# A change to a kernel

A Trainium2 kernel in Tile. Each change is traced through the code before it is run; then its result is given, and at the end why.

## The inputs

From the reference program:

~~~python
D_MODEL = 1024
BATCH = 1
SEQ = 256
DEPTH = 1
A_HEADS = 8
A_HEAD_DIM = 64
A_WIDTH = A_HEADS * A_HEAD_DIM
MOBA_BLOCK = 256
MOBA_TOPK = 3
MOBA_Q_CHUNK = 32
B_HEADS = 8
B_NOPE = 64
B_ROPE = 32
B_V = 64
B_WIDTH = B_HEADS * B_V
Q_LORA = 256
KV_LORA = 128
MLA_Q_BLOCK = 128
PEER_HEADS = 8
PEER_NKEYS = 128
PEER_EXPERTS = PEER_NKEYS * PEER_NKEYS
PEER_HALF = 128
PEER_QDIM = 2 * PEER_HALF
PEER_TOPK = 16
PEER_TOKEN_CHUNK = 128
ROPE_THETA = 10000.0
RMS_EPS = 1e-6
IN_WIDTHS = (A_WIDTH, A_WIDTH, A_WIDTH, Q_LORA, KV_LORA, B_ROPE, D_MODEL, D_MODEL)
IN_TOTAL = 3 * A_WIDTH + Q_LORA + KV_LORA + B_ROPE + 2 * D_MODEL
kernel_name = "hybrid_moba_mla_peer_block"
_drawn_inputs = setup_inputs
def setup_inputs(seed: int = 0) -> dict:
    key = jax.random.key(seed)
    ks = jax.random.split(key, 20)
    f32 = jnp.float32
    L = DEPTH
    def nrm(k, shape, scale):
        return jax.random.normal(k, shape, f32) * scale
    def gain(k, shape):
        return 1.0 + 0.02 * jax.random.normal(k, shape, f32)
    x = jax.random.normal(ks[0], (BATCH, SEQ, D_MODEL), f32)
    positions = jnp.broadcast_to(jnp.arange(SEQ, dtype=jnp.int32), (BATCH, SEQ))
    return {
        "x": x,
        "positions": positions,
        "mix_norm_g": gain(ks[1], (L, D_MODEL)),
        "w_in": nrm(ks[2], (L, D_MODEL, IN_TOTAL), D_MODEL ** -0.5),
        "q_norm_g": gain(ks[3], (L, Q_LORA)),
        "w_q_up": nrm(ks[4], (L, Q_LORA, B_HEADS * (B_NOPE + B_ROPE)), Q_LORA ** -0.5),
        "kv_norm_g": gain(ks[5], (L, KV_LORA)),
        "w_kv_up": nrm(ks[6], (L, KV_LORA, B_HEADS * (B_NOPE + B_V)), KV_LORA ** -0.5),
        "w_branch_a": nrm(ks[7], (L, A_WIDTH, D_MODEL), A_WIDTH ** -0.5),
        "w_branch_b": nrm(ks[8], (L, B_WIDTH, D_MODEL), B_WIDTH ** -0.5),
        "w_out": nrm(ks[9], (L, D_MODEL, D_MODEL), D_MODEL ** -0.5),
        "ffn_norm_g": gain(ks[10], (L, D_MODEL)),
        "w_peer_query": nrm(ks[11], (L, D_MODEL, PEER_HEADS * PEER_QDIM), D_MODEL ** -0.5),
        "peer_sub_keys_1": nrm(ks[12], (L, PEER_HEADS, PEER_NKEYS, PEER_HALF), PEER_HALF ** -0.5),
        "peer_sub_keys_2": nrm(ks[13], (L, PEER_HEADS, PEER_NKEYS, PEER_HALF), PEER_HALF ** -0.5),
        "peer_expert_u": nrm(ks[14], (L, PEER_EXPERTS, D_MODEL), D_MODEL ** -0.5),
        "peer_expert_v": nrm(ks[15], (L, PEER_EXPERTS, D_MODEL), (PEER_HEADS * PEER_TOPK) ** -0.5),
        "final_norm_g": gain(ks[16], (D_MODEL,)),
    }
def setup_inputs(seed=0):
    import zlib
    import numpy as np
    out = dict(_drawn_inputs(seed))
    spreads = {}
    factors = {'mix_norm_g': 8.0,
     'q_norm_g': 8.0,
     'kv_norm_g': 8.0,
     'ffn_norm_g': 45.906,
     'final_norm_g': 8.203}
    for name, (base, spread) in spreads.items():
        noise = np.random.default_rng([zlib.crc32(name.encode()), seed]).standard_normal(out[name].shape)
        drawn = base * np.exp(spread * noise) if base else spread * noise
        out[name] = __import__('jax').numpy.asarray(drawn.astype(out[name].dtype))
    for name, factor in factors.items():
        out[name] = (out[name] * factor).astype(out[name].dtype)
    return out
~~~

## The kernel

This version passes the check below.

~~~python
import math
from contextlib import ExitStack
import ml_dtypes
import numpy as np
import concourse.bass as bass
import concourse.tile as tile
from concourse import mybir
from concourse._compat import with_exitstack
F32 = mybir.dt.float32
F32R = mybir.dt.float32r
BF = mybir.dt.bfloat16
U32 = mybir.dt.uint32
I32 = mybir.dt.int32
AF = mybir.ActivationFunctionType
OP = mybir.AluOpType
AX = mybir.AxisListType
P = 128
T = 256
NT = 2
D = 1024
ND = 8
H = 8
EPS = 1e-6
NEG = -1.0e30
NA = 7
NCAND = 16 + 8 * NA + 8
CHUNKS = (416, 512, 512, 512, 512, 512, 512, 512)
SCALE_A = 1.0 / math.sqrt(64)
SCALE_B = 1.0 / math.sqrt(96)
NZ = 8
NB = 2
NP = 8
C_ID, C_FREQ, C_W = 0, 128, 176
B_ID, B_MASK, B_I16, B_IOTA, B_W = 0, 128, 384, 640, 1664
@with_exitstack
def block_kernel(ctx, tc, consts, constb, pos, x, g_mix, g_ffn, g_fin, w_in, g_q, w_qup, g_kv, w_kvup,
                 w_ba, w_bb, w_out, w_pq, keys, exp_u, exp_v, out):
    nc = tc.nc
    V, S, G, PE = nc.vector, nc.scalar, nc.gpsimd, nc.tensor
    ctx.enter_context(tc.manual_schedule())
    per = ctx.enter_context(tc.tile_pool(name="per", bufs=1))
    wp = ctx.enter_context(tc.tile_pool(name="wp", bufs=4))
    ps = ctx.enter_context(tc.tile_pool(name="ps", bufs=1, space=bass.MemoryType.PSUM))
    dram = ctx.enter_context(tc.tile_pool(name="dram", bufs=1, space=bass.MemoryType.DRAM))
    def acc():
        return ps.tile([P, 512], F32, name="acc", tag="acc", bufs=4)
    def sct():
        return ps.tile([P, 512], F32, name="sc", tag="sc", bufs=2)
    def trt():
        return ps.tile([P, 512], F32, name="tr", tag="tr", bufs=2)
    units = []
    def add(ap, w):
        units.append((ap, w))
        return len(units) - 1
    def flat_units(t, off, n, w):
        return [add(t[:, off + u * w: off + (u + 1) * w], w) for u in range(n)]
    def chunk_units(c):
        return flat_units(w_in, sum(CHUNKS[:c]) * 8, 4, 2 * CHUNKS[c])
    U_C = {c: chunk_units(c) for c in range(3)}
    U_QUP = flat_units(w_qup, 0, 2, 768)
    U_KVUP = flat_units(w_kvup, 0, 1, 1024)
    for c in range(3, 8):
        U_C[c] = chunk_units(c)
    U_BA = [flat_units(w_ba, 2048 * hf, 2, 1024) for hf in range(2)]
    U_BB = [flat_units(w_bb, 2048 * hf, 2, 1024) for hf in range(2)]
    U_OUT = {}
    for dq in range(2):
        for hf in range(2):
            for u in range(2):
                k = 4 * hf + 2 * dq + u
                U_OUT[hf, 2 * dq + u] = add(w_out[:, 1024 * k:1024 * (k + 1)], 1024)
    U_Q, U_U, U_V = {}, {}, {}
    def add_q(h):
        for c in range(2 * h, 2 * h + 2):
            units.append((w_pq[c * P:(c + 1) * P, :], 1024))
            U_Q[c] = len(units) - 1
    def add_u(j):
        units.append((exp_u[j], 1024))
        U_U[j] = len(units) - 1
    for h in range(H):
        add_q(h)
    for j in range(P):
        add_u(j)
    for j in range(P):
        units.append((exp_v[:, j, :], 1024))
        U_V[j] = len(units) - 1
    lo_eng = {i: True for c in range(4, 8) for i in U_C[c]}
    lo_eng.update({i: True for hf in range(2) for i in U_BA[hf]})
    lo_eng.update({U_Q[i]: True for i in range(16)})
    lo_eng.update({U_U[j]: True for j in range(NP)})
    raw, split = {}, {}
    state = {"dma": 0, "split": 0, "end": len(units)}
    def emit_dma():
        i = state["dma"]
        if i >= state["end"]:
            return
        ap, w = units[i]
        raw[i] = wp.tile([P, 1024], F32, name="raw")
        nc.sync.dma_start(raw[i][:, :w], ap)
        state["dma"] += 1
    def emit_split(later=None):
        i = state["split"]
        if i >= state["end"]:
            return
        while state["dma"] <= min(i + 3, state["end"] - 1):
            emit_dma()
        ap, w = units[i]
        r = raw.pop(i)
        hi = wp.tile([P, 1024], F32R, name="hi")
        lo = wp.tile([P, 1024], F32R, name="lo")
        S.activation(hi[:, :w], r[:, :w], AF.Copy)
        e = G if lo_eng.get(i) else V
        def lower():
            e.tensor_tensor(lo[:, :w], r[:, :w], hi[:, :w].bitcast(F32), op=OP.subtract)
        if later is None:
            lower()
        else:
            later.append(lower)
        split[i] = (hi, lo)
        state["split"] += 1
    def wget(i, ahead=2):
        while state["split"] <= min(i + ahead, state["end"] - 1):
            emit_split()
        return split.pop(i)
    def mm3(o, sh, sl, mh, ml, start, stop):
        PE.matmul(o, sh, mh, start=start, stop=False)
        PE.matmul(o, sh, ml, start=False, stop=False)
        PE.matmul(o, sl, mh, start=False, stop=stop)
    ident = per.tile([P, P], F32, name="ident")
    c16 = per.tile([P, B_IOTA - B_I16], BF, name="c16")
    i16b = c16.rearrange("p (a k) -> p a k", a=16)
    iota = per.tile([P, P, NB], BF, name="iota")
    small = per.tile([P, 64], F32, name="small")
    nc.gpsimd.memset(small[:, 63:64], -0.5)
    h2 = per.tile([P, ND, 2, T], F32R, name="h2")
    h2h, h2l = h2[:, :, 0], h2[:, :, 1]
    x2d = dram.tile([T, D], F32, name="x2d")
    gd = dram.tile([P * P * P, 1], F32, name="gd")
    gld = dram.tile([P, P, P], F32, name="gld")
    p1 = ExitStack()
    pb = p1.enter_context(tc.tile_pool(name="pb", bufs=1))
    def n4(name):
        return pb.tile([P, 1024], F32, name=name, tag="n4", bufs=8)
    def t8(name):
        return pb.tile([P, 8, T], F32R, name=name, tag="t8", bufs=4)
    zero = pb.tile([P, 512], F32, name="zero")
    nc.gpsimd.memset(zero, 0.0)
    ones = pb.tile([P, P], F32, name="ones")
    nc.gpsimd.memset(ones, 1.0)
    xt = [n4("x0"), n4("x1")]
    gr, g0 = n4("gr"), n4("g0")
    V.memset(gr, 0.0)
    nc.scalar.dma_start(g0[0:1, :], g_mix)
    nc.scalar.dma_start(ident, consts[:, C_ID:C_ID + P])
    freq = pb.tile([P, 48], F32, name="freq")
    nc.scalar.dma_start(freq, consts[:, C_FREQ:C_FREQ + 48])
    for hf in range(2):
        cs = slice(hf * 512, (hf + 1) * 512)
        for t in range(NT):
            nc.sync.dma_start(xt[t][:, cs], x[t * P:(t + 1) * P, cs])
        for _ in range(2):
            emit_dma()
    zb = zero.bitcast(BF)
    def idle(n):
        o = sct()
        for _ in range(n):
            PE.matmul(o, zb[:, :P], zb[:, :512], start=True, stop=True)
    idle(5)
    gbp = [acc(), acc()]
    def spread(hf):
        cs = slice(hf * 512, (hf + 1) * 512)
        PE.matmul(gbp[hf], ones, gr[:, cs], start=True, stop=True)
    V.tensor_copy(gr[0:1, :512], g0[0:1, :512])
    V.tensor_copy(gr[0:1, 512:], g0[0:1, 512:])
    spread(0)
    idle(2)
    posi = pb.tile([P, 16], I32, name="posi")[:, :NT]
    nc.gpsimd.dma_start(posi, pos)
    gqb = pb.tile([P, 384], F32, name="gqb")
    cb = pb.tile([P, B_I16], BF, name="cb")
    identb = cb[:, B_ID:B_ID + P]
    maskb = cb[:, B_MASK:B_MASK + 2 * P]
    def late_constants():
        nc.gpsimd.dma_start(c16, constb[:, B_I16:B_IOTA])
        nc.gpsimd.dma_start(cb, constb[:, :B_I16])
    tok = small[:, 44:45]
    tokw = pb.tile([P, P], F32, name="tokw")
    zq = [0]
    def clear_gates():
        if zq[0] < NZ:
            w = P * P // NZ
            dst = gd[zq[0] * P * w:(zq[0] + 1) * P * w, :].rearrange("(p a c) o -> p a (c o)", p=P, c=512)
            nc.scalar.dma_start(dst, zero[:, None, :].to_broadcast([P, w // 512, 512]))
            zq[0] += 1
    def rsqrt_mean(ss, n):
        G.tensor_scalar(ss, ss, 1.0 / n, EPS, op0=OP.mult, op1=OP.add)
        G.tensor_tensor(ss, ss, small[:, 63:64], op=OP.pow)
    def quad_T(src, dh, dl, t, b0, nb=4, scale=None, ps_=trt, diag=None):
        tr = ps_()
        for b in range(nb):
            bs = slice(b * P, (b + 1) * P)
            if diag is None:
                PE.transpose(tr[:, bs], src[:, bs], ident)
            else:
                PE.matmul(tr[:, bs], src[:, bs], diag, start=True, stop=True)
        tv = tr[:, :nb * P].rearrange("p (b n) -> p b n", b=nb)
        dst = (slice(None), slice(b0, b0 + nb), slice(t * P, (t + 1) * P))
        if scale is None:
            S.activation(dh[dst], tv, AF.Copy)
            V.tensor_tensor(dl[dst], tv, dh[dst].bitcast(F32), op=OP.subtract)
        else:
            S.activation(dh[dst], tv, AF.Copy, scale=scale)
            V.scalar_tensor_tensor(dl[dst], tv, scale, dh[dst].bitcast(F32), op0=OP.mult, op1=OP.subtract)
    hTh, hTl = t8("hTh"), t8("hTl")
    xg = [n4("xg") for _ in range(NT)]
    def gain_mul(t, hf):
        cs = slice(hf * 512, (hf + 1) * 512)
        V.tensor_tensor(xg[t][:, cs], xt[t][:, cs], gbp[hf], op=OP.mult)
    def x_T(t, hf):
        quad_T(xg[t][:, hf * 512:(hf + 1) * 512], hTh, hTl, t, 4 * hf)
    rs1 = [small[:, t:t + 1] for t in range(NT)]
    def row_scales():
        for t in range(NT):
            junk = n4("junk")
            S.activation(junk, xt[t], AF.Square, accum_out=rs1[t])
            rsqrt_mean(rs1[t], D)
    nstep = [0]
    def step(ids, u, nd, w, th, tl, tiles, before=None, ahead=2):
        nstep[0] += 1
        if nstep[0] > 4 and nstep[0] % 4 == 0:
            clear_gates()
        hi, lo = wget(ids[u], ahead)
        for low in range(2):
            for t in range(NT):
                if before and not low:
                    before(t)
                sl = slice(t * P, (t + 1) * P)
                o = tiles[t][:, :w]
                for k in range(2):
                    db, ws = 2 * u + k, slice(k * w, (k + 1) * w)
                    if low:
                        PE.matmul(o, th[:, db, sl], lo[:, ws], start=False, stop=db == nd - 1)
                    else:
                        PE.matmul(o, th[:, db, sl], hi[:, ws], start=db == 0, stop=False)
                        PE.matmul(o, tl[:, db, sl], hi[:, ws], start=False, stop=False)
    def chunk(c, between=()):
        tiles = [acc(), acc()]
        for u in range(4):
            step(U_C[c], u, ND, CHUNKS[c], hTh, hTl, tiles)
            if u < len(between):
                between[u]()
        return tiles
    def first_chunk():
        tiles = [acc(), acc()]
        gain_mul(0, 0)
        gain_mul(1, 0)
        x_T(0, 0)
        emit_split()
        x_T(1, 0)
        spread(1)
        step(U_C[0], 0, ND, CHUNKS[0], hTh, hTl, tiles, ahead=1)
        gain_mul(0, 1)
        gain_mul(1, 1)
        emit_split()
        step(U_C[0], 1, ND, CHUNKS[0], hTh, hTl, tiles, ahead=0, before=lambda t: t and x_T(0, 1))
        x_T(1, 1)
        step(U_C[0], 2, ND, CHUNKS[0], hTh, hTl, tiles, ahead=1)
        nc.sync.dma_start(gqb[:, :256], g_q.to_broadcast([P, 256]))
        nc.sync.dma_start(gqb[:, 256:], g_kv.to_broadcast([P, 128]))
        step(U_C[0], 3, ND, CHUNKS[0], hTh, hTl, tiles)
        row_scales()
        late_constants()
        emit_split()
        return tiles
    def rope(dst, src, cs, sn, nh, half):
        tc_ = pb.tile([P, 512], F32, name="rc", tag="rc", bufs=2)
        ts_ = pb.tile([P, 512], F32, name="rs", tag="rs", bufs=2)
        w = nh * 2 * half
        sh = [P, nh, 2, half]
        s4 = src.rearrange("p h (z f) -> p h z f", z=2)
        V.tensor_tensor(tc_[:, :w].rearrange("p (h z f) -> p h z f", h=nh, z=2), s4,
                        cs[:, None, None, :].to_broadcast(sh), op=OP.mult)
        V.tensor_tensor(ts_[:, :w].rearrange("p (h z f) -> p h z f", h=nh, z=2), s4,
                        sn[:, None, None, :].to_broadcast(sh), op=OP.mult)
        c3 = tc_[:, :w].rearrange("p (h z) -> p h z", h=nh)
        s3 = ts_[:, :w].rearrange("p (h z) -> p h z", h=nh)
        G.tensor_tensor(dst[:, :, :half], c3[:, :, :half], s3[:, :, half:], op=OP.subtract)
        G.tensor_tensor(dst[:, :, half:], c3[:, :, half:], s3[:, :, :half], op=OP.add)
    posf = pb.tile([P, 32], F32, name="posf")[:, :NT]
    G.tensor_copy(posf, posi)
    ang = pb.tile([P, NT, 48], F32, name="ang")
    kk = pb.tile([P, NT, 48], F32, name="kk")
    kc = pb.tile([P, NT, 48], F32, name="kc")
    arg = pb.tile([P, 2, NT, 48], F32, name="arg")
    trig = pb.tile([P, 2, NT, 48], F32, name="trig")
    trs = pb.tile([P, 2, NT, 32], F32, name="trs")
    def token_numbers():
        V.scalar_tensor_tensor(tokw.rearrange("p (a k) -> p a k", a=8), i16b[:, :8], 16.0,
                               i16b.rearrange("p k a -> p a k")[:, :8], op0=OP.mult, op1=OP.add)
        V.tensor_copy(iota, tokw[:, :, None].to_broadcast([P, P, NB]))
        V.tensor_tensor(tokw, ident, tokw, op=OP.mult)
        V.tensor_reduce(tok, tokw, AX.X, OP.add)
    def angles():
        for t in range(NT):
            G.tensor_scalar(ang[:, t], freq, posf[:, t:t + 1], None, op0=OP.mult)
        MAGIC = 1.5 * 2.0 ** 23
        C1 = 6.28125
        C2 = float(np.float32(np.round((2 * math.pi - C1) * 2 ** 20) / 2 ** 20))
        C3 = 2 * math.pi - C1 - C2
        for w in range(2):
            G.tensor_scalar(kk, ang, 1.0 / (2 * math.pi), 0.25 if w == 0 else 0.0, op0=OP.mult, op1=OP.add)
            G.tensor_scalar(kk, kk, MAGIC, None, op0=OP.add)
            G.tensor_scalar(kk, kk, MAGIC, None, op0=OP.subtract)
            a = arg[:, w]
            for c, prev in ((C1, ang), (C2, a), (C3, a)):
                G.tensor_scalar(kc, kk, -c, None, op0=OP.mult)
                G.tensor_tensor(a, kc, prev, op=OP.add)
            if w == 0:
                G.tensor_scalar(a, a, math.pi / 2, None, op0=OP.add)
            G.tensor_scalar(a, a, 3.1415925, -3.1415925, op0=OP.min, op1=OP.max)
    def sines():
        S.activation(trig, arg, AF.Sin)
        for t in range(NT):
            V.tensor_scalar(trs[:, :, t], trig[:, :, t, :32], rs1[t], None, op0=OP.mult)
    angles()
    lat = first_chunk()
    sines()
    cTh = pb.tile([P, 3, T], F32R, name="cTh")
    cTl = pb.tile([P, 3, T], F32R, name="cTl")
    kpe = pb.tile([P, NT, 32], F32, name="kpe")
    cn = [n4("cn"), n4("cn")]
    def latent_sums(t):
        c = cn[t]
        S.activation(c[:, :416], lat[t][:, :416], AF.Copy, scale=rs1[t])
        for k, (a, b) in enumerate(((0, 256), (256, 384))):
            ss = small[:, 4 + 2 * t + k:5 + 2 * t + k]
            S.activation(c[:, 512 + a:512 + b], c[:, a:b], AF.Square, accum_out=ss)
            rsqrt_mean(ss, b - a)
    def latent_norm(t):
        c = cn[t]
        for k, (a, b) in enumerate(((0, 256), (256, 384))):
            ss = small[:, 4 + 2 * t + k:5 + 2 * t + k]
            V.scalar_tensor_tensor(c[:, 512 + a:512 + b], c[:, a:b], ss, gqb[:, a:b], op0=OP.mult, op1=OP.mult)
        rope(kpe[:, t:t + 1, :], c[:, None, 384:416], trig[:, 0, t, 32:48], trig[:, 1, t, 32:48], 1, 16)
    for t in range(NT):
        latent_sums(t)
    qk_n = [n4("qk"), n4("qk")]
    qaT = pb.tile([P, 4, T], F32, name="qaT", tag="t4", bufs=4)
    kaT = pb.tile([P, 4, T], F32, name="kaT", tag="t4", bufs=4)
    def qa_evac(tiles, which):
        for t in range(NT):
            rope(qk_n[t][:, which * 512:(which + 1) * 512].rearrange("p (h z) -> p h z", h=H),
                 tiles[t].rearrange("p (h z) -> p h z", h=H), trs[:, 0, t], trs[:, 1, t], H, 32)
    def qa_T(which, dst):
        for t in range(NT):
            tr = trt()
            for b in range(4):
                PE.transpose(tr[:, b * P:(b + 1) * P],
                             qk_n[t][:, which * 512 + b * P:which * 512 + (b + 1) * P], ident)
            S.activation(dst[:, :, t * P:(t + 1) * P], tr.rearrange("p (b n) -> p b n", b=4), AF.Copy)
    qps = chunk(1, (lambda: latent_norm(0), lambda: latent_norm(1)))
    qa_evac(qps, 0)
    for t in range(NT):
        quad_T(cn[t][:, 512:], cTh, cTl, t, 0, nb=3)
    kps = chunk(2, (token_numbers,))
    qa_evac(kps, 1)
    qa_T(0, qaT)
    qb_n = [n4("qb"), n4("qb")]
    kb_n = [n4("kb"), n4("kb")]
    vb = [pb.tile([P, 512], F32, name="vb", tag="v", bufs=4) for _ in range(NT)]
    va = [pb.tile([P, 512], F32, name="va", tag="v", bufs=4) for _ in range(NT)]
    for hf in range(2):
        tiles = [acc(), acc()]
        hi, lo = wget(U_QUP[hf])
        for t in range(NT):
            sl = slice(t * P, (t + 1) * P)
            for b in range(2):
                bs = slice(b * 384, (b + 1) * 384)
                mm3(tiles[t][:, :384], cTh[:, b, sl], cTl[:, b, sl], hi[:, bs], lo[:, bs], b == 0, b == 1)
        for t in range(NT):
            src = tiles[t][:, :384].rearrange("p (h z) -> p h z", h=4)
            dst = qb_n[t][:, hf * 384:(hf + 1) * 384].rearrange("p (h z) -> p h z", h=4)
            S.activation(dst[:, :, :64], src[:, :, :64], AF.Copy)
            rope(dst[:, :, 64:], src[:, :, 64:], trig[:, 0, t, 32:48], trig[:, 1, t, 32:48], 4, 16)
    hi, lo = wget(U_KVUP[0])
    for hf in range(2):
        for t in range(NT):
            sl = slice(t * P, (t + 1) * P)
            kd = kb_n[t][:, :768].rearrange("p (h z) -> p h z", h=H)
            ku = acc()
            cs = slice(hf * 512, (hf + 1) * 512)
            mm3(ku, cTh[:, 2, sl], cTl[:, 2, sl], hi[:, cs], lo[:, cs], True, True)
            kv = ku.rearrange("p (h z) -> p h z", h=4)
            S.activation(kd[:, 4 * hf:4 * hf + 4, :64], kv[:, :, :64], AF.Copy)
            V.tensor_copy(vb[t][:, hf * 256:(hf + 1) * 256].rearrange("p (h z) -> p h z", h=4), kv[:, :, 64:])
            if hf == 0:
                G.tensor_copy(kd[:, :, 64:], kpe[:, t:t + 1, :].to_broadcast([P, H, 32]))
    vps = chunk(3)
    qa_T(1, kaT)
    for t in range(NT):
        S.activation(va[t], vps[t], AF.Copy, scale=rs1[t])
    qbT = t8("qbT")
    kbT = t8("kbT")
    def mla_T(src, dst, t, hf):
        tr = acc()
        for b in range(4):
            h = 4 * hf + b
            PE.transpose(tr[:96, b * P:(b + 1) * P], src[t][:, h * 96:(h + 1) * 96], ident)
        V.tensor_copy(dst.bitcast(F32)[:96, 4 * hf:4 * hf + 4, t * P:(t + 1) * P],
                      tr[:96].rearrange("p (b n) -> p b n", b=4))
    mla_steps = [(s, d, t, hf) for s, d in ((qb_n, qbT), (kb_n, kbT)) for t in range(NT) for hf in range(2)]
    ya = pb.tile([P, NT, 512], F32, name="ya", tag="y", bufs=2)
    yb = pb.tile([P, NT, 512], F32, name="yb", tag="y", bufs=2)
    heads = []
    for h in range(H):
        r = slice((h % 2) * 64, (h % 2) * 64 + 64)
        heads.append((qaT[r, h // 2, :], kaT[r, h // 2, :], va, h, SCALE_A, ya))
    for h in range(H):
        heads.append((qbT.bitcast(F32)[:96, h, :], kbT.bitcast(F32)[:96, h, :], vb, h, SCALE_B, yb))
    live = {}
    def att_a(i):
        q, k, v, h, sc, y = heads[i]
        s = sct()
        PE.matmul(s[:, :256], q[:, 128:], k, start=True, stop=False, skip_group_check=True)
        PE.matmul(s[:, 256:384], q[:, :128], k[:, :128], start=False, stop=False, skip_group_check=True)
        PE.matmul(s[:, 128:384], identb, maskb, start=False, stop=True, skip_group_check=True)
        st = pb.tile([P, 16], F32, name="st", tag="st", bufs=4)
        V.tensor_reduce(st[:, 0:1], s[:, 256:384], AX.X, OP.max)
        V.tensor_reduce(st[:, 1:2], s[:, :256], AX.X, OP.max)
        V.tensor_scalar(st[:, 2:4], st[:, 0:2], -sc, None, op0=OP.mult)
        p = pb.tile([P, 384], F32, name="p", tag="p", bufs=2)
        S.activation(p[:, :128], s[:, 256:384], AF.Exp, bias=st[:, 2:3], scale=sc, accum_out=st[:, 4:5])
        S.activation(p[:, 128:], s[:, :256], AF.Exp, bias=st[:, 3:4], scale=sc, accum_out=st[:, 5:6])
        live[i] = (p, st)
    def att_b(i):
        p, st = live[i]
        tr = trt()
        for b in range(3):
            PE.transpose(tr[:, b * P:(b + 1) * P], p[:, b * P:(b + 1) * P], ident)
        pt = pb.tile([P, 384], F32, name="pt", tag="pt", bufs=2)
        V.tensor_copy(pt, tr[:, :384])
        live[i] = (pt, st, tr)
    def att_c(i):
        q, k, v, h, sc, y = heads[i]
        pt, st, tr = live.pop(i)
        hs = slice(h * 64, (h + 1) * 64)
        PE.matmul(tr[:, 384:448], pt[:, :128], v[0][:, hs], start=True, stop=True)
        PE.matmul(tr[:, 448:512], pt[:, 128:256], v[0][:, hs], start=True, stop=False)
        PE.matmul(tr[:, 448:512], pt[:, 256:384], v[1][:, hs], start=False, stop=True)
        V.reciprocal(st[:, 6:8], st[:, 4:6])
        V.tensor_tensor(y[:, :, hs], tr[:, 384:512].rearrange("p (t z) -> p t z", t=2),
                        st[:, 6:8, None].to_broadcast([P, 2, 64]), op=OP.mult)
    tg = [[pb.tile([P, 1024], F32, name=f"tg{g}{t}") for t in range(NT)] for g in range(2)]
    rsh = small[:, 12:14]
    V.tensor_scalar(rsh, small[:, 0:2], 0.5, None, op0=OP.mult)
    yT = {}
    def y_T(y, g, t):
        if t == 0:
            yT[g] = [pb.tile([P, 4, T], F32R, name=f"yT{g}{k}", tag="t4", bufs=4) for k in range(2)]
        quad_T(y[:, t], yT[g][0], yT[g][1], t, 0, ps_=acc)
    def gate_gen(c):
        tiles = [acc(), acc()]
        for u in range(4):
            step(U_C[4 + c], u, ND, 512, hTh, hTl, tiles)
            if u == 3:
                for t in range(NT):
                    S.activation(tg[c // 2][t][:, (c % 2) * 512:(c % 2 + 1) * 512], tiles[t], AF.Tanh,
                                 scale=rsh[:, t:t + 1])
            yield
    def branch_gen(g, hf):
        tiles = [acc(), acc()]
        cs = slice(hf * 512, (hf + 1) * 512)
        for u in range(2):
            step((U_BA, U_BB)[g][hf], u, 4, 512, yT[g][0], yT[g][1], tiles)
            if u == 1:
                for t in range(NT):
                    V.scalar_tensor_tensor(tg[g][t][:, cs], tg[g][t][:, cs], 1.0, tiles[t], op0=OP.add, op1=OP.mult)
                    if g == 1:
                        V.tensor_tensor(tg[1][t][:, cs], tg[1][t][:, cs], tg[0][t][:, cs], op=OP.add)
            yield
    def fillers():
        for c in range(4):
            yield from gate_gen(c)
        for hf in range(2):
            yield from branch_gen(0, hf)
    fill = fillers()
    def filler():
        next(fill, None)
    NHD = 2 * H
    for i in range(NHD + 2):
        if i < NHD:
            att_a(i)
        if i < 8:
            mla_T(*mla_steps[i])
        filler()
        if 0 < i <= NHD:
            att_b(i - 1)
        if i > 1:
            att_c(i - 2)
        if i in (11, 12):
            y_T(ya, 0, i - 11)
    filler()
    for t in range(NT):
        y_T(yb, 1, t)
    filler()
    filler()
    mTh, mTl = t8("mTh"), t8("mTl")
    def merge_T(hf):
        for t in range(NT):
            quad_T(tg[1][t][:, hf * 512:(hf + 1) * 512], mTh, mTl, t, 4 * hf, scale=0.5)
    for _ in branch_gen(1, 0):
        pass
    bb1 = branch_gen(1, 1)
    next(bb1)
    merge_T(0)
    for _ in bb1:
        pass
    gb = n4("gb")
    nc.gpsimd.dma_start(gb, g_ffn.to_broadcast([P, D]))
    wo = [[acc(), acc()], [acc(), acc()]]
    for hf in range(2):
        for u in range(2):
            step({k: U_OUT[hf, k] for k in range(4)}, u, ND, 512, mTh, mTl, wo[hf])
            if (hf, u) == (0, 0):
                merge_T(1)
    x2 = [n4("x2") for _ in range(NT)]
    hg = [n4("hg") for _ in range(NT)]
    ss2 = small[:, 32:38]
    dg = [gqb[:, t * P:(t + 1) * P] for t in range(NT)]
    def residual(t, a, b, k, last_part=None):
        cs = slice(a, b)
        if last_part is None:
            V.tensor_tensor(x2[t][:, cs], wo[a // 512][t][:, a % 512:a % 512 + b - a], xt[t][:, cs], op=OP.add)
        else:
            V.tensor_tensor(x2[t][:, cs], x2[t][:, cs], last_part[:, :b - a], op=OP.add)
        S.activation(tg[0][t][:, cs], x2[t][:, cs], AF.Square, accum_out=ss2[:, 2 * k + t:2 * k + t + 1])
    def h2_gain(t, a, b):
        V.tensor_tensor(hg[t][:, a:b], x2[t][:, a:b], gb[:, a:b], op=OP.mult)
    def h2_T(t, hf, ps_=trt):
        quad_T(hg[t][:, hf * 512:(hf + 1) * 512], h2h, h2l, t, 4 * hf, ps_=ps_, diag=dg[t])
    wl = {(hf, u): wget(U_OUT[hf, 2 + u], 0) for hf in range(2) for u in range(2)}
    def out_mm(t, a, b, own=None):
        sl = slice(t * P, (t + 1) * P)
        hf, c0 = divmod(a, 512)
        for k in range(4):
            hi, lo = wl[hf, k // 2]
            cs = slice((k % 2) * 512 + c0, (k % 2) * 512 + c0 + b - a)
            o = wo[hf][t][:, c0:c0 + b - a] if own is None else own[:, :b - a]
            mm3(o, mTh[:, 4 + k, sl], mTl[:, 4 + k, sl], hi[:, cs], lo[:, cs], own is not None and k == 0, k == 3)
    def sq_sum(t, k, last=False):
        ss = ss2[:, t:t + 1]
        if k == 0:
            V.tensor_scalar(ss, ss, 1.0 / D, EPS, op0=OP.mult, op1=OP.add)
        else:
            V.scalar_tensor_tensor(ss, ss2[:, 2 * k + t:2 * k + t + 1], 1.0 / D, ss, op0=OP.mult, op1=OP.add)
        if last:
            G.tensor_tensor(ss, ss, small[:, 63:64], op=OP.pow)
            S.activation(dg[t], ident, AF.Copy, scale=ss)
    for hf in range(2):
        out_mm(0, 512 * hf, 512 * hf + 512)
        residual(0, 512 * hf, 512 * hf + 512, hf)
        h2_gain(0, 512 * hf, 512 * hf + 512)
        sq_sum(0, hf, hf == 1)
    lower = []
    emit_split(lower)
    out_mm(1, 0, 512)
    residual(1, 0, 512, 0)
    h2_gain(1, 0, 512)
    out_mm(1, 512, 768)
    residual(1, 512, 768, 1)
    V.tensor_tensor(x2[1][:, 768:], wo[1][1][:, 256:], xt[1][:, 768:], op=OP.add)
    sq_sum(1, 0)
    h2_gain(1, 512, 768)
    sq_sum(1, 1)
    own = sct()
    out_mm(1, 768, 1024, own)
    residual(1, 768, 1024, 2, own)
    h2_gain(1, 768, 1024)
    sq_sum(1, 2, True)
    lower.pop()()
    h2_T(0, 0, acc)
    h2_T(0, 1)
    idle(5)
    h2_T(1, 0)
    h2_T(1, 1, acc)
    for t in range(NT):
        nc.sync.dma_start(x2d[t * P:(t + 1) * P, :], x2[t])
    p1.close()
    mp = ctx.enter_context(tc.tile_pool(name="mp", bufs=1))
    gm = mp.tile([P, P, T], F32, name="gm")
    at = [0]
    def temp(cols):
        a = at[0]
        n = -(-cols // T)
        at[0] = a + n
        return gm[:, P - a - n:P - a, :].rearrange("p a b -> p (a b)")[:, :cols]
    HG = H // 2
    BT = [(t, g) for t in range(NT) for g in range(2)]
    def chk(ap):
        return ap.rearrange("p (c h k) -> p c h k", c=2, h=HG)
    kt = temp(2 * H * P).rearrange("p (c n) -> p c n", n=P)
    nc.sync.dma_start(kt, keys)
    mval = {b: chk(temp(P)) for b in BT}
    midx = {b: chk(temp(P).bitcast(U32)) for b in BT}
    cand = {b: temp(HG * NCAND).rearrange("p (h c) -> p h c", h=HG) for b in BT}
    bpos = {b: temp(HG * 16).bitcast(U32).rearrange("p (h k) -> p h k", h=HG) for b in BT}
    best = {b: temp(64).rearrange("p (h k) -> p h k", h=HG) for b in BT}
    dec = temp(6 * 64).rearrange("p (c k) -> p c k", c=6)
    oh = temp(1024).bitcast(BF).rearrange("p (h a k) -> p h a k", h=H, a=16)
    ix = temp(P).bitcast(BF).rearrange("p (h z) -> p h z", z=2)
    ab = temp(64).bitcast(BF).rearrange("p (c h k) -> p c h k", c=2, h=HG)
    rep = [temp(P) for _ in range(2)]
    ij = temp(P).rearrange("p (c k) -> p c k", c=2)
    sel = temp(3 * P).rearrange("p (c k) -> p c k", c=3)
    gate = [mp.tile([P, 64], F32, name=f"gate{g}") for g in range(2)]
    addr = [mp.tile([P, 64], U32, name=f"addr{g}") for g in range(2)]
    ijT = mp.tile([P, 2, P], BF, name="ijT")
    gTh = mp.tile([P, P], F32R, name="gTh")
    gTl = mp.tile([P, P], F32, name="gTl")
    gsum = small[:, 48:52]
    T0, T1 = slice(0, P), slice(P, T)
    held = []
    gp = ctx.enter_context(tc.tile_pool(name="gp", bufs=4))
    def spill():
        while held:
            k, g = held.pop()
            nc.sync.dma_start(gld[k], g)
    def gelu_in(j, so, keep=False):
        S.activation(gm[:, j, T0], so[:, T0], AF.Gelu)
        gl = gp.tile([P, P], F32, name="gs", bufs=3)
        S.activation(gl, so[:, T1], AF.Gelu)
        if keep:
            V.tensor_tensor(gm[:, j, T1], gm[:, j, T1], gl, op=OP.mult)
        else:
            spill()
            held.append((j, gl))
    def u_mm(j):
        hi, lo = wget(U_U[j])
        s = sct()
        so = s[:, :T]
        for b in range(ND):
            bs = slice(b * P, (b + 1) * P)
            PE.matmul(so, hi[:, bs], h2h[:, b, :], start=b == 0, stop=False)
            PE.matmul(so, hi[:, bs], h2l[:, b, :], start=False, stop=False)
            PE.matmul(so, lo[:, bs], h2h[:, b, :], start=False, stop=b == ND - 1)
        return so
    def u_block(j, keep=False):
        gelu_in(j, u_mm(j), keep)
    def u_wide(j):
        hi, lo = wget(U_U[j])
        s = sct()
        for b in range(ND):
            PE.matmul(s, hi[:, b * P:(b + 1) * P], h2[:, b].rearrange("p z n -> p (z n)"), start=b == 0, stop=False)
        for b in range(ND):
            PE.matmul(s[:, :T], lo[:, b * P:(b + 1) * P], h2h[:, b, :], start=False, stop=b == ND - 1)
        return s
    def u_sum(s):
        u = gp.tile([P, T], F32, name="us", tag="us", bufs=3)
        S.activation(u, s[:, T:], AF.Copy)
        V.tensor_tensor(u, u, s[:, :T], op=OP.add)
        return u
    qs = {}
    p2 = ExitStack()
    qp = p2.enter_context(tc.tile_pool(name="qp", bufs=1))
    def query(n):
        hi, lo = wget(U_Q[n])
        q = sct()
        for k, (w, m) in enumerate(((hi, h2h), (hi, h2l), (lo, h2h))):
            for b in range(ND):
                PE.matmul(q[:, :T], w[:, b * P:(b + 1) * P], m[:, b, :], start=k == 0 and b == 0, stop=k == 2 and b == ND - 1)
        qs[n] = qp.tile([P, T], F32, name="qt", bufs=4)
        S.activation(qs[n], q[:, :T], AF.Copy)
    def scores(n):
        s = acc()[:, :T].rearrange("p (t n) -> p t n", t=NT)
        qt = qs.pop(n)
        for t in range(NT):
            PE.matmul(s[:, t, :], qt[:, t * P:(t + 1) * P], kt[:, n, :], start=True, stop=True)
        g, r = divmod(n // 2, HG)
        top16([(mval[t, g][:, n % 2, r, :], midx[t, g][:, n % 2, r, :], s[:, t, :], rep[t]) for t in range(NT)])
    def top16(jobs):
        n = range(len(jobs))
        for val, idx, src, r in jobs:
            V.max(val[:, 0:8], src)
        for val, idx, src, r in jobs:
            V.match_replace(r, val[:, 0:8], src, -3.0e38)
        for val, idx, src, r in jobs:
            V.max_index(idx[:, 0:8], val[:, 0:8], src)
        for val, idx, src, r in jobs:
            V.max(val[:, 8:16], r)
        for val, idx, src, r in jobs:
            V.max_index(idx[:, 8:16], val[:, 8:16], r)
    def candidates(b):
        m, c = mval[b], cand[b]
        V.tensor_tensor(c[:, :, 0:16], m[:, 0, :, 0:1].to_broadcast([P, HG, 16]), m[:, 1], op=OP.add)
        V.tensor_tensor(c[:, :, 16:16 + 8 * NA].rearrange("p h (a b) -> p h a b", a=NA),
                        m[:, 0, :, 1:1 + NA, None].to_broadcast([P, HG, NA, 8]),
                        m[:, 1, :, None, 0:8].to_broadcast([P, HG, NA, 8]), op=OP.add)
        V.tensor_tensor(c[:, :, 16 + 8 * NA:], m[:, 0, :, 1 + NA:16],
                        m[:, 1, :, 0:1].to_broadcast([P, HG, 8]), op=OP.add)
    def retrieve_top(b, h):
        c, pos = cand[b], bpos[b]
        top16([(best[b][:, h + k, :], pos[:, h + k, :], c[:, h + k, :], rep[k][:, :NCAND]) for k in range(2)])
    def gates(b):
        t, g = b
        return sel[:, 2, g * 64:(g + 1) * 64] if t else gate[g]
    def gate_in(b):
        V.tensor_tensor(gates(b).rearrange("p (h k) -> p h k", h=HG), best[b],
                        best[b][:, :, 0:1].to_broadcast([P, HG, 16]), op=OP.subtract)
    def gate_exp(b):
        S.activation(gates(b), gates(b), AF.Exp)
    def gate_norm(b):
        e = gates(b).rearrange("p (h k) -> p h k", h=HG)
        V.tensor_reduce(gsum, e, AX.X, OP.add)
        V.reciprocal(gsum, gsum)
        V.tensor_tensor(e, e, gsum[:, :, None].to_broadcast([P, HG, 16]), op=OP.mult)
    def decode(b):
        d = dec
        pf = bpos[b].rearrange("p h k -> p (h k)")
        V.tensor_copy(ix, midx[b].rearrange("p c h k -> p (c h k)")[:, :, None].to_broadcast([P, P, 2]))
        V.tensor_scalar(d[:, 0].bitcast(U32), pf, 3, None, op0=OP.logical_shift_right)
        V.tensor_scalar(d[:, 1].bitcast(U32), pf, 7, None, op0=OP.bitwise_and)
        V.tensor_copy(d[:, 4], pf)
        V.tensor_copy(d[:, 3], d[:, 0].bitcast(U32))
        V.tensor_copy(d[:, 5], d[:, 1].bitcast(U32))
        V.tensor_scalar(d[:, 0], d[:, 3], 1.0, 8.0, op0=OP.is_equal, op1=OP.mult)
        V.scalar_tensor_tensor(d[:, 5], d[:, 4], 15.5 + 8 * NA, d[:, 5], op0=OP.is_lt, op1=OP.mult)
        V.tensor_scalar(d[:, 3], d[:, 3], -1.0, 0.0, op0=OP.add, op1=OP.max)
        V.tensor_tensor(ab[:, 1].rearrange("p h k -> p (h k)"), d[:, 5], d[:, 0], op=OP.add)
        V.scalar_tensor_tensor(ab[:, 0].rearrange("p h k -> p (h k)"), d[:, 4], -float(8 + 8 * NA), d[:, 3],
                               op0=OP.add, op1=OP.max)
    def pick_keys(b, k):
        abv = ab.rearrange("p c h k -> p (c h) k")
        if k == 0:
            V.tensor_tensor(oh, abv[:, :, None, :].to_broadcast([P, H, 16, 16]),
                            i16b[:, None, :, :].to_broadcast([P, H, 16, 16]), op=OP.is_equal)
            return
        o2 = oh.rearrange("p h a (k z) -> p (h a) k z", z=2)
        V.tensor_tensor(o2, o2, ix[:, :, None, :].to_broadcast([P, P, 8, 2]), op=OP.mult)
    def fold_keys(b):
        n = 8
        while n > 1:
            V.tensor_tensor(oh[:, :, :n], oh[:, :, :n], oh[:, :, n:2 * n], op=OP.add)
            n //= 2
        o4 = oh.rearrange("p (c h) a k -> p c h a k", c=2)
        t, g = b
        dst = sel[:, 0:2, g * 64:(g + 1) * 64] if t else ij
        V.tensor_tensor(dst.rearrange("p c (h k) -> p c h k", h=HG), o4[:, :, :, 0], o4[:, :, :, 1], op=OP.add)
        if t == 0:
            V.scalar_tensor_tensor(ij[:, 0], ij[:, 1], float(P), ij[:, 0], op0=OP.mult, op1=OP.add)
            V.tensor_scalar(addr[g], ij[:, 0], float(P), tok, op0=OP.mult, op1=OP.add)
    SYNC = mybir.DependencyInfo(mybir.DependencyClass.Sync, mybir.DependencyReason.DATA)
    ends = []
    def post(g):
        for h in range(HG):
            own = []
            for k in range(16):
                c = slice(16 * h + k, 16 * h + k + 1)
                i = nc.gpsimd.indirect_dma_start(
                    out=gd[:, :], out_offset=bass.IndirectOffsetOnAxis(ap=addr[g][:, c], axis=0),
                    in_=gate[g][:, c], in_offset=None, compute_op=OP.add if g or h else OP.bypass).ins
                nc.gpsimd.nop()
                for m in own:
                    tc.declare_no_dep(i, m, reason="other experts")
                if k == 0:
                    for m in ends:
                        tc.add_manual_dep(i, m.name, SYNC, reason="same tokens, next head")
                own.append(i)
            ends[:] = own
    BO = ((0, 0), (1, 0), (0, 1), (1, 1))
    def find():
        for b in BO:
            candidates(b)
            retrieve_top(b, 0)
            yield
            retrieve_top(b, 2)
            gate_in(b)
            yield
    def read():
        for b in BO:
            decode(b)
            yield
            pick_keys(b, 0)
            yield
            if b == BO[0]:
                for e in BO:
                    gate_exp(e)
            pick_keys(b, 1)
            yield
            gate_norm(b)
            fold_keys(b)
            if b[0] == 0:
                post(b[1])
            yield
            yield
    work = find()
    for n in range(2 * H):
        query(n)
        if n:
            scores(n - 1)
        if n > H and n % 2:
            next(work)
    done = [0]
    def more_u(n):
        for _ in range(n):
            u_block(done[0])
            done[0] += 1
    more_u(1)
    scores(2 * H - 1)
    p2.close()
    for _ in range(4):
        more_u(1)
        next(work)
    while done[0] < NP - 2:
        more_u(1)
    for _ in read():
        more_u(1)
    def index_T():
        tr = trt()
        for k in range(2):
            PE.transpose(tr[:, k * P:(k + 1) * P], sel[:, k], ident)
        S.activation(ijT, tr[:, :2 * P].rearrange("p (k n) -> p k n", k=2), AF.Copy)
    def gate_T():
        tr = trt()
        PE.transpose(tr[:, :P], sel[:, 2], ident)
        S.activation(gTh, tr[:, :P], AF.Copy)
        V.tensor_tensor(gTl, tr[:, :P], gTh.bitcast(F32), op=OP.subtract)
    more_u(1)
    index_T()
    gate_T()
    more_u(1)
    p3 = ExitStack()
    op = p3.enter_context(tc.tile_pool(name="op", bufs=2))
    NQ = P // NB
    ohi, ohj, ohw, gps = {}, {}, {}, {}
    def onehots(q):
        if q < NQ:
            qs_ = slice(q * NB, (q + 1) * NB)
            ohj[q] = op.tile([P, P, NB], BF, name="oj")
            V.tensor_tensor(ohj[q], ijT[:, 1, None, qs_].to_broadcast([P, P, NB]), iota, op=OP.is_equal)
            ohi[q] = op.tile([P, NB, P], F32R, name="oi")
            V.tensor_tensor(ohi[q], ijT[:, 0, qs_, None].to_broadcast([P, NB, P]),
                            iota[:, None, :, 0].to_broadcast([P, NB, P]), op=OP.is_equal)
    def weigh(q):
        if q < NQ:
            o = ohj.pop(q)
            ohw[q] = op.tile([P, NB, 2, P], F32R, name="ow")
            for k in range(NB):
                t = slice(q * NB + k, q * NB + k + 1)
                S.activation(ohw[q][:, k, 0], o[:, :, k], AF.Copy, scale=gTh.bitcast(F32)[:, t])
                V.tensor_scalar(ohw[q][:, k, 1], o[:, :, k], gTl[:, t], None, op0=OP.mult)
    def scatter(q):
        oi, ow = ohi.pop(q), ohw.pop(q)
        gps[q] = acc().rearrange("p (t z n) -> p t z n", t=NB, z=2)
        for k in range(NB):
            PE.matmul(gps[q][:, k], oi[:, k], ow[:, k], start=True, stop=True)
    def place(q):
        gv = gps.pop(q).rearrange("p t z n -> p z n t")
        dst = gm[:, :, P + q * NB:P + (q + 1) * NB]
        S.activation(dst, gv[:, 0], AF.Copy)
        V.tensor_tensor(dst, dst, gv[:, 1], op=OP.add)
    onehots(0)
    weigh(0)
    onehots(1)
    more_u(1)
    pend = None
    for q in range(NQ):
        scatter(q)
        u = u_sum(pend[1]) if pend else None
        weigh(q + 1)
        onehots(q + 2)
        new = done[0], u_wide(done[0])
        done[0] += 1
        if pend:
            gelu_in(pend[0], u)
        pend = new
        place(q)
        if q % 3 == 2:
            u = u_sum(pend[1])
            new = done[0], u_wide(done[0])
            done[0] += 1
            gelu_in(pend[0], u)
            pend = new
    gelu_in(pend[0], u_sum(pend[1]))
    spill()
    p3.close()
    NS = done[0]
    pend = None
    while done[0] < P - 8:
        u = u_sum(pend[1]) if pend else None
        new = done[0], u_wide(done[0])
        done[0] += 1
        if pend:
            gelu_in(pend[0], u, True)
        pend = new
    if pend:
        gelu_in(pend[0], u_sum(pend[1]), True)
    vp = ctx.enter_context(tc.tile_pool(name="vp", bufs=6))
    av, rl = {}, {}
    gview = gd.rearrange("(j i t) o -> j i (t o)", j=P, i=P)
    def reload(j):
        if j < P:
            rl[j] = gp.tile([P, T], F32, name="rl", tag="us", bufs=3)
            i = nc.sync.dma_start(rl[j][:, T0], gview[j]).ins
            for m in ends:
                tc.add_manual_dep(i, m.name, SYNC, reason="gates of all heads")
            if j < NS:
                nc.sync.dma_start(rl[j][:, T1], gld[j])
    def a_mult(j):
        if j < P:
            w = T if j < NS else P
            V.tensor_tensor(gm[:, j, :w], gm[:, j, :w], rl.pop(j)[:, :w], op=OP.mult)
    def a_split(j):
        ah = vp.tile([P, T], F32R, name="ah", tag="s1")
        al = vp.tile([P, T], F32R, name="al", tag="s1")
        S.activation(ah, gm[:, j, :], AF.Copy)
        V.tensor_tensor(al, gm[:, j, :], ah.bitcast(F32), op=OP.subtract)
        av[j] = (ah, al)
    yo = [[acc(), acc()], [acc(), acc()]]
    LAST = 3
    def v_mm(j, t, a=0, b=1024, own=None):
        hi, lo, ah, al = vv[j]
        sl = slice(t * P, (t + 1) * P)
        cuts = [(c, min(c + 512, b)) for c in range(a, b, 512)]
        for st, mv in ((ah, hi), (ah, lo), (al, hi)):
            for c, d in cuts:
                o = yo[t][c // 512][:, c % 512:c % 512 + d - c] if own is None else own[:, :d - c]
                PE.matmul(o, st[:, sl], mv[:, c:d], start=j == (0 if own is None else P - LAST) and mv is hi and st is ah,
                          stop=j == P - 1 and st is al)
    vv = {}
    for j in range(3):
        reload(j)
    for j in range(done[0], P):
        if j == P - 3:
            a_mult(0)
            a_mult(1)
            a_split(0)
        u_block(j, True)
    for j in range(P):
        if j + 1 < P:
            a_split(j + 1)
        a_mult(j + 2)
        reload(j + 3)
        vv[j] = (*wget(U_V[j]), *av.pop(j))
        if j < P - LAST:
            for t in range(NT):
                v_mm(j, t)
            del vv[j]
    def spent(k):
        return gm[:, 4 * k:4 * k + 4, :].rearrange("p a b -> p (a b)")
    xr = [spent(t) for t in range(NT)]
    gf, xo = spent(2), spent(3)
    xg = [spent(4 + t) for t in range(NT)]
    for t in range(NT):
        nc.sync.dma_start(xr[t], x2d[t * P:(t + 1) * P, :])
    nc.sync.dma_start(gf, g_fin.to_broadcast([P, D]))
    ssf = small[:, 40:44]
    ssl = small[:, 52:53]
    def last_add(t, a, b, ss, own=None):
        cs = slice(a, b)
        p = yo[t][a // 512][:, a % 512:a % 512 + b - a] if own is None else own[:, :b - a]
        V.tensor_tensor(xr[t][:, cs], xr[t][:, cs], p, op=OP.add)
        S.activation(xo[:, cs], xr[t][:, cs], AF.Square, accum_out=ss)
    def last_gain(e, t, a, b):
        e.tensor_tensor(xg[t][:, a:b], xr[t][:, a:b], gf[:, a:b], op=OP.mult)
    def last_sum(t, part=None, last=False):
        ss = ssf[:, t:t + 1]
        if part is None:
            V.tensor_scalar(ss, ss, 1.0 / D, EPS, op0=OP.mult, op1=OP.add)
        else:
            V.scalar_tensor_tensor(ss, part, 1.0 / D, ss, op0=OP.mult, op1=OP.add)
        if last:
            G.tensor_tensor(ss, ss, small[:, 63:64], op=OP.pow)
    def finish(t, a, b, e, q):
        ss = ssf[:, t:t + 1]
        if e is S:
            S.activation(xg[t][:, a:b], xg[t][:, a:b], AF.Copy, scale=ss)
        else:
            e.tensor_scalar(xg[t][:, a:b], xg[t][:, a:b], ss, None, op0=OP.mult)
        q.dma_start(out[t * P:(t + 1) * P, a:b], xg[t][:, a:b])
    for j in range(P - LAST, P):
        v_mm(j, 0)
    for j in range(P - LAST, P):
        v_mm(j, 1, 0, 512)
    for j in range(P - LAST, P):
        v_mm(j, 1, 512, 768)
    own = trt()
    for j in range(P - LAST, P):
        v_mm(j, 1, 768, 1024, own)
    s0, s1 = ssf[:, 2:3], ssf[:, 3:4]
    last_add(0, 0, 512, ssf[:, 0:1])
    last_gain(G, 0, 0, 512)
    last_add(0, 512, 1024, s0)
    last_gain(V, 0, 512, 1024)
    last_sum(0)
    last_sum(0, s0, True)
    last_add(1, 0, 512, ssf[:, 1:2])
    finish(0, 0, 512, V, nc.sync)
    finish(0, 512, 1024, G, nc.sync)
    last_add(1, 512, 768, s1)
    V.tensor_tensor(xr[1][:, 768:], xr[1][:, 768:], yo[1][1][:, 256:], op=OP.add)
    last_add(1, 768, 1024, ssl, own)
    last_sum(1)
    last_sum(1, s1)
    last_gain(V, 1, 512, 1024)
    last_sum(1, ssl, True)
    V.scalar_tensor_tensor(xg[1][:, :512], xr[1][:, :512], ssf[:, 1:2], gf[:, :512], op0=OP.mult, op1=OP.mult)
    nc.sync.dma_start(out[P:2 * P, :512], xg[1][:, :512])
    finish(1, 512, 1024, S, nc.scalar)
_OUTS = [((T, D), 'float32')]
def _constants():
    c = np.zeros((P, C_W), np.float32)
    c[:, C_ID:C_ID + P] = np.eye(P)
    for o, dim in ((0, 64), (32, 32)):
        f = np.float32(10000.0) ** (-np.arange(0, dim, 2, dtype=np.float32) / np.float32(dim))
        c[:, C_FREQ + o:C_FREQ + o + dim // 2] = f.astype(np.float32)
    b = np.zeros((P, B_W), np.float32)
    b[:, B_ID:B_ID + P] = np.eye(P)
    b[:, B_MASK:B_MASK + 2 * P] = np.where(np.arange(2 * P)[None, :] % P <= np.arange(P)[:, None], 0.0, NEG)
    b[:, B_I16:B_I16 + 256] = np.repeat(np.arange(16), 16)
    b[:, B_IOTA:B_IOTA + 1024] = np.repeat(np.arange(P), 8)
    return c, b.astype(ml_dtypes.bfloat16)
def _layout(x, positions, mix_norm_g, w_in, q_norm_g, w_q_up, kv_norm_g, w_kv_up, w_branch_a, w_branch_b,
            w_out, ffn_norm_g, w_peer_query, peer_sub_keys_1, peer_sub_keys_2, peer_expert_u,
            peer_expert_v, final_norm_g):
    def halves(a, nd, n):
        a = np.asarray(a)[0].reshape(nd, P, 2, n)
        return a.transpose(1, 2, 0, 3).reshape(P, 2 * nd * n)
    c32, c16 = _constants()
    w = np.asarray(w_in)[0]
    edges = {0: 1536, 1: 0, 2: 512, 3: 1024, 4: 1952, 5: 2464, 6: 2976, 7: 3488}
    wi = np.concatenate([w[:, edges[c]:edges[c] + n].reshape(8, P, n).transpose(1, 0, 2).reshape(P, 8 * n)
                         for c, n in enumerate(CHUNKS)], axis=1)
    wq = np.asarray(w_peer_query)[0].reshape(8, P, 16, P).transpose(2, 1, 0, 3).reshape(16 * P, 1024)
    k1, k2 = np.asarray(peer_sub_keys_1)[0], np.asarray(peer_sub_keys_2)[0]
    kt = np.stack([k1, k2], axis=1).transpose(3, 0, 1, 2).reshape(P, 16, P)
    u = np.asarray(peer_expert_u)[0].reshape(P, P, 8, P).transpose(1, 3, 2, 0).reshape(P, P, 1024)
    v = np.asarray(peer_expert_v)[0].reshape(P, P, 1024)
    return {
        "consts": c32,
        "constb": c16,
        "pos": np.asarray(positions).reshape(NT, P).T,
        "x": np.asarray(x)[0],
        "g_mix": np.asarray(mix_norm_g),
        "g_ffn": np.asarray(ffn_norm_g),
        "g_fin": np.asarray(final_norm_g)[None],
        "w_in": wi,
        "g_q": np.asarray(q_norm_g),
        "w_qup": halves(w_q_up, 2, 384),
        "g_kv": np.asarray(kv_norm_g),
        "w_kvup": np.asarray(w_kv_up)[0],
        "w_ba": halves(w_branch_a, 4, 512),
        "w_bb": halves(w_branch_b, 4, 512),
        "w_out": halves(w_out, 8, 512),
        "w_pq": wq,
        "keys": kt,
        "exp_u": u,
        "exp_v": v,
    }
def kernel(**inputs):
    import concourse.bacc as _bacc
    import concourse.tile as _tile
    from concourse import mybir as _mybir
    from concourse.bass_utils import run_bass_kernel_spmd as _run
    nc = _bacc.Bacc("TRN2", target_bir_lowering=False, num_devices=1)
    arrays, args = {}, []
    for name, a in _layout(**inputs).items():
        a = np.ascontiguousarray(a)
        arrays[f"in_{name}_dram"] = a
        args.append(nc.dram_tensor(f"in_{name}_dram", a.shape, _mybir.dt.from_np(a.dtype), kind="ExternalInput").ap())
    for i, (shape, dtype) in enumerate(_OUTS):
        dt = _mybir.dt.from_np(np.dtype(dtype))
        args.append(nc.dram_tensor(f"out_{i}_dram", shape, dt, kind="ExternalOutput").ap())
    with _tile.TileContext(nc) as tc:
        block_kernel(tc, *args)
    r = _run(nc, [arrays], core_ids=[0])
    return r.results[0]["out_0_dram"].reshape(1, T, D)
~~~

## The check

Each version is built for the chip and then run in the instruction-level simulator with its race detector on. The run must end, and the outputs must be finite and agree with the reference within bounds. A version can fail by a data race, a semaphore race, a deadlock, NaN or inf, wrong values, a read of memory that it has not written, or a refusal by the build. The simulator fills memory that was never written with NaN and refuses most reads of bytes that still belong to an earlier tile. Tile gives a tile its slot at its first write; tiles of one tag take their slots in the order in which the code first writes them, while other ready work may be reordered; a deadlock over slots is found when the kernel is built. The race detector takes semaphore waits and drains, with what follows from them, as order. Queue order serves between TensorE's matmuls and transposes, except in the row-tile case below; on another engine it does not order a compute instruction's write after an earlier compute instruction's read, whatever the distance. It also counts as data races, when nothing orders them, two engines on one PSUM bank and 32-partition quadrant, reads included; two matmuls from different row tiles of one tiling mode into one bank and quadrant; and two Pool instructions in which different Q7 cores both read or both write the same 16 partitions, the cores being counted from each operand's start partition. A wait on an engine's compute instruction covers its earlier compute instructions. Most reads of SBUF or PSUM bytes last written under another tensor's name are refused, padding included.

## Change 1, to the kernel above

~~~diff
--- before.py
+++ after.py
@@ -644,8 +644,8 @@
             PE.matmul(so, hi[:, bs], h2l[:, b, :], start=False, stop=False)
             PE.matmul(so, lo[:, bs], h2h[:, b, :], start=False, stop=b == ND - 1)
         return so
-    def u_block(j, keep=False):
-        gelu_in(j, u_mm(j), keep)
+    def u_last(j):
+        gelu_in(j, u_mm(j), True)
     def u_wide(j):
         hi, lo = wget(U_U[j])
         s = sct()
@@ -659,6 +659,18 @@
         S.activation(u, s[:, T:], AF.Copy)
         V.tensor_tensor(u, u, s[:, :T], op=OP.add)
         return u
+    pend = []
+    def u_block(j, keep=False, between=None):
+        u = u_sum(pend[0][1]) if pend else None
+        new = j, u_wide(j)
+        if between:
+            between()
+        if pend:
+            gelu_in(pend.pop()[0], u, keep)
+        pend.append(new)
+    def u_end(keep=False):
+        j, s = pend.pop()
+        gelu_in(j, u_sum(s), keep)
     qs = {}
     p2 = ExitStack()
     qp = p2.enter_context(tc.tile_pool(name="qp", bufs=1))
@@ -792,6 +804,7 @@
                 post(b[1])
             yield
             yield
+            yield
     work = find()
     for n in range(2 * H):
         query(n)
@@ -862,38 +875,24 @@
     weigh(0)
     onehots(1)
     more_u(1)
-    pend = None
+    def pair(q):
+        weigh(q + 1)
+        onehots(q + 2)
     for q in range(NQ):
         scatter(q)
-        u = u_sum(pend[1]) if pend else None
-        weigh(q + 1)
-        onehots(q + 2)
-        new = done[0], u_wide(done[0])
+        u_block(done[0], between=lambda: pair(q))
         done[0] += 1
-        if pend:
-            gelu_in(pend[0], u)
-        pend = new
         place(q)
         if q % 3 == 2:
-            u = u_sum(pend[1])
-            new = done[0], u_wide(done[0])
-            done[0] += 1
-            gelu_in(pend[0], u)
-            pend = new
-    gelu_in(pend[0], u_sum(pend[1]))
+            more_u(1)
+    u_end()
     spill()
     p3.close()
     NS = done[0]
-    pend = None
-    while done[0] < P - 8:
-        u = u_sum(pend[1]) if pend else None
-        new = done[0], u_wide(done[0])
+    while done[0] < P - 5:
+        u_block(done[0], True)
         done[0] += 1
-        if pend:
-            gelu_in(pend[0], u, True)
-        pend = new
-    if pend:
-        gelu_in(pend[0], u_sum(pend[1]), True)
+    u_end(True)
     vp = ctx.enter_context(tc.tile_pool(name="vp", bufs=6))
     av, rl = {}, {}
     gview = gd.rearrange("(j i t) o -> j i (t o)", j=P, i=P)
@@ -934,7 +933,7 @@
             a_mult(0)
             a_mult(1)
             a_split(0)
-        u_block(j, True)
+        u_last(j)
     for j in range(P):
         if j + 1 < P:
             a_split(j + 1)
~~~

### Trace

1. The hunks, in order.
 - `u_block` becomes `u_last(j)`: one `sc` bank through `u_mm`, then `gelu_in(..., True)`.
 - A new list `pend`, a new `u_block(j, keep, between)` built on `u_wide`/`u_sum`, and `u_end`. They touch tags `sc` (2 PSUM banks), `us` (3 slots), `gs` (3 slots), plus `gm` and `gld`.
 - `read()` gains one `yield` per `b`.
 - The expert loop calls `u_block(..., between=lambda: pair(q))` and `more_u(1)`, then `u_end()`. The local `pend = None` variables go.
 - The kept loop ends at `P - 5` instead of `P - 8`, then `u_end(True)`.
 - The tail calls `u_last(j)`.

2. Names. Does anything rebind `pend`, so that the closure sees something other than a list? Both `pend = None` lines and all `pend = new` lines are deleted. What remains is `pend = []`, `pend.append(new)` and the pops. `more_u` calls `u_block(done[0])` and then increments, as it did. The lambda reads `q`, but `between()` runs inside the same call, so late binding cannot give a later `q`. No call of `u_block` with the old meaning is left, since the tail uses `u_last`. Closed.

3. Counts. `find()` yields 8 times: n = 9, 11, 13, 15 take four and the four `next(work)` calls take the rest.
 - `done` is 1 after the first `more_u(1)`, 5 after the four, and 6 after the `NP - 2` loop.
 - `read()` now yields 6 times for each of four `b`, 24 in all, so `done` reaches 30. The three later `more_u(1)` bring 33.
 - The loop over NQ = 64 adds 64, plus 21 for q = 2, 5, ..., 62. That makes 118 = `NS` (114 before).
 - The kept loop runs j = 118..122 up to 123, and the tail runs 123..127. Every j from 0 to 127 is met once and in unit order, so `split.pop(i)` finds each key.

4. Does the tail still meet its special index? `if j == P - 3` is j = 125, inside 123..127. `a_mult(0)`, `a_mult(1)` and `a_split(0)` therefore run, and the last loop continues with `a_mult(2)`. Kept.

5. The delayed gelu and its `keep` flag. The flag of the current call is applied to the previous block, so a block pending across the change of phase would get the wrong treatment. At the end of the q loop block 117 is pending. `u_end()` flushes it with keep False, and `spill()` stores its held tile to `gld[117]`. Only then is `NS = 118` taken.
 The next loop starts with an empty list. Its calls flush 118..121 with keep True, and `u_end(True)` flushes 122. `a_mult` takes `w = T if j < NS`: rows 0..117 multiply both halves, with the right half reloaded from `gld`. Rows 118..127 multiply only T0, because T1 was already multiplied in `gelu_in`. These agree. By then all 64 `place` calls have written T1, so the kept multiply reads finished gates.

6. Overlay of scratch on `gm`. Does the larger early count reach scratch rows? Adding `temp` rows: `kt` 8, `mval` 4, `midx` 4, `cand` 4×2 (320 columns each), `bpos` 4, `best` 4, `dec` 2, `oh` 4, `ix` 1, `ab` 1, `rep` 2, `ij` 1, `sel` 2. That is 45 rows, 83..127. Blocks issued before the q loop are at most 0..32, and the last gelu there is row 31. Rows 83 up are reached only inside the q loop, after `index_T` and `gate_T` have read `sel`. All these views belong to the one tile `gm`, so no other tensor name owns the bytes and Tile sees the overlap. The margin is large.

7. PSUM slots. `sc` has two banks. In a steady call `u_sum(pend[0][1])` emits the reads of the older bank before `u_wide(j)` takes the next one. Trip by trip, block 0 takes bank A and stays pending. Block 1 emits the S and V reads of A, then writes B. Block 2 emits the reads of B, then writes A, waiting on reads already emitted.
 During the first pending period `scores(15)` uses `acc`, and `index_T`/`gate_T` use `tr`, so no third `sc` is requested while one is held. All queries precede the first `more_u`. After `u_end(True)` nothing is pending, so `u_last` has both banks. No slot cycle.

8. Bank sharing in `u_sum`. S reads `s[:, T:]` and V reads `s[:, :T]` of one bank, and the Trainium skill's PSUM page makes such parallel reads a collision. Here V's `tensor_tensor(u, u, s[:, :T])` reads `u`, which the S copy writes, so Tile places a wait between them. The later matmul into that bank waits for V's release, which comes after S. Ordered.

9. Accumulation bits. `u_wide` starts with `start=b == 0` over the whole 512-column bank, so earlier `query` bits in it are cleared. Later matmuls write subsets of those columns and accumulate. The right half holds hi·h2l and the left half hi·h2h + lo·h2h. Their sum is the same three products as `u_mm`, with only fp32 addition order changed. The first early call reads `h2`, complete since `h2_T`.

10. SBUF slots. `us` has three slots: each `u` is read by the two Gelu instructions of the same call, so at most one is unfinished in program order. `reload(0..2)` then takes three, after `u_end(True)` has emitted the last readers, and `u_last` requests none. `reload(3)` in the final loop follows `a_mult(0)` at j = 125.
 `gs` has three slots: one tile is held until the next `spill()`, and the new one coexists with it. `gp` opens before `p2`, with the same tags and widths as before. The first `u_block` makes no `us` or `gs` tile, so early use begins after `p2.close()`. No total grows.

11. Queues and the Pool engine. A spill DMA on sync waits for the gelu of one earlier block, whose weight loads were emitted before it, so no backward wait arises. `lo_eng` still sends U_U[0..7] to Pool. The first `post(0)` follows the third `more_u` of `read()`, with `done` = 9, so those subtractions are emitted first, behind no scatter. The extra `yield` comes after `post` and changes none of `ends`.

12. The q loop's emission. At q = 0: scatter, `u_sum` of block 32, weigh(1), onehots(2), `u_wide(33)`, gelu 32, place(0). At q = 2 a `more_u` follows. At q = 63 both `weigh` and `onehots` skip, and place(63) ends the trip. This is the former order except that something is already pending at q = 0. The `op` pool's two-deep tiles are requested and consumed in the same sequence.

13. Forecast: no fault found. The riskiest new access is the delayed gelu across the change of `keep`; `u_end()` followed by `spill()` before `NS = done[0]` closes it. Next is early use of the `sc` pair, closed by `u_sum` being emitted before `u_wide`. The change should pass.

Verdict before the run: it passes the check (chance of passing: 93 in 100).

### Result

The version passed the check.

## Why change 1 passed

A near version deadlocked:

~~~text
DeadlockException: Deadlock detected!
Tile us_7840 (needed by I-7841, InstActivation from kernel.py::647) is waiting for a slot of tag 'us' (without tag= or offset=, a tile's tag is its name) of pool 'gp' (bufs=3); all of that tag's slots are held by rl_7808, rl_7811, rl_7814.
Tile sc_7879 (needed by I-7880, InstMatmult from kernel.py::641) is waiting for a slot of tag 'sc' (without tag= or offset=, a tile's tag is its name) of pool 'ps' (bufs=2); all of that tag's slots are held by sc_7823, sc_7849.
[cut]
~~~

From that version to this one:

~~~diff
--- before.py
+++ after.py
@@ -635,4 +635,16 @@
             spill()
             held.append((j, gl))
+    def u_mm(j):
+        hi, lo = wget(U_U[j])
+        s = sct()
+        so = s[:, :T]
+        for b in range(ND):
+            bs = slice(b * P, (b + 1) * P)
+            PE.matmul(so, hi[:, bs], h2h[:, b, :], start=b == 0, stop=False)
+            PE.matmul(so, hi[:, bs], h2l[:, b, :], start=False, stop=False)
+            PE.matmul(so, lo[:, bs], h2h[:, b, :], start=False, stop=b == ND - 1)
+        return so
+    def u_last(j):
+        gelu_in(j, u_mm(j), True)
     def u_wide(j):
         hi, lo = wget(U_U[j])
@@ -878,4 +890,8 @@
     p3.close()
     NS = done[0]
+    while done[0] < P - 5:
+        u_block(done[0], True)
+        done[0] += 1
+    u_end(True)
     vp = ctx.enter_context(tc.tile_pool(name="vp", bufs=6))
     av, rl = {}, {}
@@ -918,6 +934,5 @@
             a_mult(1)
             a_split(0)
-        u_block(j, True)
-    u_end(True)
+        u_last(j)
     for j in range(P):
         if j + 1 < P:
~~~

It holds because no `us` tile is requested while `reload(0)` to `reload(2)` hold all three slots of that tag. `rl` and the `u` of `u_sum` share `tag="us", bufs=3` in `gp`, and the first `rl` slots are freed by `a_mult(0)` and `a_mult(1)`, emitted at `j == P - 3`.

In the near version the tail, 118 to 127, called `u_block(j, True)`. Its second call runs `u_sum` for block 118, which needs a `us` slot before any `a_mult` is emitted. The message says the same: `us_7840` waits while `rl_7808`, `rl_7811` and `rl_7814` hold the tag. `sc_7879` waits too: the two `sc` banks, likely those of blocks 118 and 119, stay held. `a_mult(0)` is likely stuck on the Vector queue behind the add of `u_sum`.

Here `while done[0] < P - 5` and `u_end(True)` flush blocks 118 to 122 before the reloads. The tail, 123 to 127, calls `u_last(j)`, whose `u_mm` accumulates in one `sc` tile and takes no `us`. The deciding rule, slots per tag given in first-write order, comes from the check's statement, and it closes a cycle here because `tc.manual_schedule()` keeps each engine's written order, with `a_mult(0)` behind the add; the message shows which tiles hold the slots and which wait. The build of the near version stopped, so nothing of it ran.

On a chip. No chip run of this version is shown, and a pass in the simulator leaves that open.

The trace in hindsight. The forecast was right. Step 10 decided it: `reload(0..2)` takes three slots "after `u_end(True)` has emitted the last readers, and `u_last` requests none". That is the near version's fault, though step 13 ranked the `keep` change as riskier.

Step 12 is false: "weigh(1), onehots(2), `u_wide(33)`" and "the former order". `u_block` runs `new = j, u_wide(j)` before `between()`, so `u_wide(33)` precedes `weigh(1)` and `onehots(2)`; the old loop had them the other way. The slip hides a real reordering, which the pass shows to be harmless in the check.

The counts 33, 118 and 45 rows recompute correctly. The result settles the slot doubts of steps 7 and 10.

To carry over. When a helper that takes a pool slot is moved into a phase where another tile of the same tag holds every slot, check whether the release is emitted before the helper's request.
